# A change to a kernel

A Trainium2 kernel in raw Bass. Each change is traced through the code before it is run; then its result is given, and at the end why.

## The inputs

From the reference program:

~~~python
D_MODEL = 1024
BATCH = 1
SEQ = 512
DEPTH = 1
N_META = 16
HEAD_DIM = 64
SWA_Q_HEADS = D_MODEL // (2 * HEAD_DIM)
SWA_KV_HEADS = max(SWA_Q_HEADS // 4, 1)
SWA_GROUP = SWA_Q_HEADS // SWA_KV_HEADS
FOX_HEADS = D_MODEL // (2 * HEAD_DIM)
SWA_Q_W = SWA_Q_HEADS * HEAD_DIM
SWA_KV_W = SWA_KV_HEADS * HEAD_DIM
FOX_W = FOX_HEADS * HEAD_DIM
D_MIX = SWA_Q_W + FOX_W
OFF_QA = SWA_Q_W
OFF_KA = OFF_QA + SWA_KV_W
OFF_VA = OFF_KA + SWA_KV_W
OFF_QB = OFF_VA + FOX_W
OFF_KB = OFF_QB + FOX_W
OFF_VB = OFF_KB + FOX_W
D_PROJ = OFF_VB + FOX_HEADS
WINDOW = 128
BLOCK = 128
N_BUCKETS = 32
MAX_DISTANCE = 128
D_FF = -(-8 * D_MODEL // (3 * 256)) * 256
EPS = 1e-6
NEG_INF = -1e30
DEPTH_2 = 2
CONF_WIDTH = 512
CONF_KERNEL = 31
SC_WIDTH = 512
SC_KERNEL = 3
MLA_HEADS = 8
QK_NOPE = 64
QK_ROPE = 32
V_HEAD = 64
Q_LORA = 384
KV_LORA = 256
MLA_WIDTH = MLA_HEADS * V_HEAD
ROPE_THETA = 10000.0
Q_BLOCK = 128
N_BRANCH = 3
LN_EPS = 1e-5
RMS_EPS = 1e-6
ADA_SCALE = 0.5
def setup_inputs(seed=0):
    out = dict(first_inputs(seed))
    for name, value in second_inputs(seed + 1).items():
        if name != "x":
            out[name + "_2"] = value
    return out
def setup_inputs(seed=0):
    import zlib
    import numpy as np
    out = dict(_drawn_inputs(seed))
    spreads = {}
    factors = {'sinks': 8.0,
     'b_ada_2': 4.742,
     'conv_a_w_2': 3.335,
     'conv_a_b_2': 8.0,
     'ln_a_g_2': 8.0,
     'ln_a_b_2': 8.0,
     'w_a_out_2': 3.112,
     'q_norm_g_2': 8.0,
     'kv_norm_g_2': 8.0,
     'w_uq_2': 8.0,
     'w_ukv_2': 5.327,
     'w_c_out_2': 5.282}
    for name, (base, spread) in spreads.items():
        noise = np.random.default_rng([zlib.crc32(name.encode()), seed]).standard_normal(out[name].shape)
        drawn = base * np.exp(spread * noise) if base else spread * noise
        out[name] = __import__('jax').numpy.asarray(drawn.astype(out[name].dtype))
    for name, factor in factors.items():
        out[name] = (out[name] * factor).astype(out[name].dtype)
    return out
~~~

## The kernel

This version passes the check below. Parts that the changes do not touch are left out, as marked.

~~~python
import math
from contextlib import ExitStack
import numpy as np
import concourse.bass as bass
from concourse import mybir
ALU = mybir.AluOpType
ACT = mybir.ActivationFunctionType
AX = mybir.AxisListType
F32 = mybir.dt.float32
F32R = mybir.dt.float32r
I32 = mybir.dt.int32
P = 128
T = 512
NM = 16
D = 1024
KD = D // P
DH = 64
HEADS = 8
FF = 2816
KF = FF // P
NB = T // P
LAYERS = 2
CA, TAPS, CB = 512, 31, 3
KC = CA // P
BIG = 1e30
DEEPNORM_ALPHA = (2 * LAYERS) ** 0.25
MLA_SCALE = (64 + 32) ** -0.5
TWO_PI_1 = 6.28125
TWO_PI_2 = float(np.float32(int((2 * math.pi - TWO_PI_1) * 2 ** 20) / 2 ** 20))
TWO_PI_3 = 2 * math.pi - TWO_PI_1 - TWO_PI_2
ROUND = 1.5 * 2 ** 23
SLOT = 2048
NBUF = 3
S_IN, S_OUT, S_GU, S_DOWN = 0, 9, 13, 35
SLOTS1 = 46
L_BANK1 = 3 + 2 + 4 + 4 + 6
L_LAT, L_CG, L_UQ, L_UKV, L_A, L_B, L_M, L_WO = 0, 3, 5, 7, 8, 14, 22, 40
SLOTS2 = 44
N_SLOTS = SLOTS1 + LAYERS * SLOTS2
ROW_W, ROW_M = 384, 272
ROW = ROW_W + ROW_M
V_BADA, V_CAW = 0, 24
V_CAB = V_CAW + KC * TAPS
V_LAG, V_LAB = V_CAB + KC, V_CAB + 2 * KC
V_CBW = V_LAB + KC
V_QG = V_CBW + KC * CB
V_KG = V_QG + 3
V_LG, V_LB = V_KG + 2, V_KG + 2 + KD
NV2 = V_LB + KD
def tri(b):
    return b * (b + 1) // 2
class Tally:
    def __init__(self, base=0):
        self.base, self.n = base, 0
    def add(self, k=1):
        self.n += k
    def val(self, extra=0):
        return self.base + (self.n + extra)
class Fills:
    def __init__(self, base0=0, base1=0):
        self.f = [Tally(base0), Tally(base1)]
    def take(self, b):
        self.f[b].add()
        return self.f[b].val()
class Chain:
    def __init__(self, eng, sem, base=0):
        self.eng, self.sem, self.base, self.n = eng, sem, base, 0
    def mark(self, ins):
        ins.then_inc(self.sem, 1)
        self.n += 1
        return self.n
    def need(self, mark):
        self.eng.wait_ge(self.sem, self.base + mark)
    def link(self, ins):
        self.need(self.mark(ins))
TF1, TF2 = 3 + NB + 1 + 3 + 6 + 6 + KF + KD - 1, 68
FILL1 = (5 + 3 + 4 + 4 + KF + 1, 4 + 3 + 4 + 4 + KF + 1)
FILL2 = 56
EARLY = KD // 2
SQ1, SQ2 = 4 * KD, 5 + 2 * KC + EARLY + KD
SPREADS1 = 4
SQUARES2 = 5 + KC + KD + 2
# ... lines 83 to 88 stand in the diff
S_Q2, S_QA, S_OF, S_OW = 6, 7, 9, 11
Q2_TILES, QA_TILES, OF_TILES = 2, 4, 8
DENSE_STEPS = KD * (Q2_TILES + QA_TILES) + 4 * OF_TILES
FIRST_STEPS = 7
def dense_until(j):
    return FIRST_STEPS + -(-(j + 1) * (DENSE_STEPS - FIRST_STEPS) // BATCHES)
def dense_step(i):
    n1 = KD * (Q2_TILES + QA_TILES)
    if i < n1:
        t = i // KD
        return t, i % KD, KD, S_Q2 + t // 2, t % 2
    t = (i - n1) // 4
    return Q2_TILES + QA_TILES + t, (i - n1) % 4, 4, S_OF + t // 4, t % 4
def tiles_ended(j):
    return [dense_step(i)[0] for i in range(dense_until(j - 1), dense_until(j))
            if dense_step(i)[1] == dense_step(i)[2] - 1]
SPLITS = {j0 + k: (g, k) for j0, g in ((2, 8), (9, 9), (15, 10), (22, 11), (27, 12)) for k in range(4)}
def batch_head(j):
    return 2 * (j // 4) + j % 2
def batch_blocks(j):
    first = j // 2 % 2 == 0
    if j < FOX_BATCHES:
        return (0, 3) if first else (1, 2)
    return (0, 1) if first else (2, 3)
def batch_keys(j, b):
    return NM + P * (b + 1 if j < FOX_BATCHES else min(b, 1) + 1)
def batch_columns(j):
    first, second = batch_blocks(j)
    n1, n2 = batch_keys(j, first), batch_keys(j, second)
    c2 = T - NM if j < FOX_BATCHES and second == 3 else T
    return ((first, n1, 0, 0), (second, n2, c2, n1))
def batch_turned(j):
    first, second = batch_blocks(j)
    if j >= FOX_BATCHES:
        return ((0, 0), (1, 0), (1, 1)) if second == 1 else ((2, 1), (2, 2), (3, 2), (3, 3))
    if second == 3:
        return ((0, 0), (3, 0), (3, 1), (3, 2), (3, 3))
    return ((1, 0), (2, 0), (1, 1), (2, 1), (2, 2))
def program(nc, a, out):
    ctx = ExitStack()
    with ctx:
        base = (nc.sbuf_base + 31) // 32 * 32
        at = [base]
        def sb_at(name, shape, dt, offset):
            assert offset + 4 * int(np.prod(shape[1:])) <= nc.sbuf_usable_end // 32 * 32, name
            return nc.alloc_sbuf_tensor_at(name, shape, dt, offset=offset)
        def sb(name, shape, dt=F32, offset=None):
            if offset is not None:
                at[0] = offset
            t = sb_at(name, shape, dt, at[0])
            at[0] += (4 * int(np.prod(shape[1:])) + 31) // 32 * 32
            return t
        def sem(name):
            return ctx.enter_context(nc.semaphore(name))
        h = sb("h", [P, KD, T])
        o_xh = at[0]
        Xh1 = sb("Xh1", [P, KD, NM + T], F32R)
        Xh = sb_at("Xh", [P, KD, T], F32R, o_xh)
        o_xl = at[0]
        Xl1 = sb("Xl1", [P, KD, NM + T], F32R)
        Xf1 = sb_at("Xf1", [P, KD, NM + T], F32, o_xl)
        Xl = sb_at("Xl", [P, KD, T], F32R, o_xl)
        Xf = sb_at("Xf", [P, KD, T], F32, o_xl)
        o_wlo = at[0]
        w_raw = sb("w_raw", [P, NBUF, SLOT])
        w_lo = sb_at("w_lo", [P, NBUF, SLOT], F32R, o_wlo)
        o_whi = at[0]
        w_hi = sb("w_hi", [P, NBUF, SLOT], F32R)
        ident = sb("ident", [P, P])
        ones = sb("ones", [P, P])
        mask = sb("mask", [P, NM + 384 + P])
        vec1 = sb("vec1", [P, 4 * KD])
        vec2 = sb("vec2", [P, LAYERS, NV2])
        ropec = sb("ropec", [P, 4])
        ada = sb("ada", [P, LAYERS * 24])
        eps = sb("eps", [P, 2])
        pos = sb_at("pos", [P, T], I32, at[0])
        rope_q = sb("rope_q", [P, T])
        o_sq = at[0]
        sq = sb("sq", [P, 2, T])
        acc = sb("acc", [P, T])
        R = sb("R", [P, T])
# ... lines 171 to 257 left out
        sig = sq[:, 0, :]
# ... lines 259 to 282 left out
        ps = ctx.enter_context(nc.psum_tensor("ps", [P, 8 * T], F32))
        def bank(b, n=T, p0=0, p1=P, c0=0):
# ... lines 285 to 302 left out
        bank_read = [sem("bank_read0"), sem("bank_read1")]
        sq_ready = sem("sq_ready")
        sq_added = sem("sq_added")
        sum_full = sem("sum_full")
        diag_done = sem("diag_done")
        r_spread = sem("r_spread")
        mean_added = sem("mean_added")
        mean_full = sem("mean_full")
# ... lines 311 to 316 left out
        rt_done = sem("rt_done")
# ... lines 318 to 387 left out
        h_scaled = sem("h_scaled")
# ... lines 389 to 408 left out
        def _(pool):
# ... lines 410 to 422 left out
            def add_up(n, norm, tiles):
                if not (isinstance(norm, int) and norm == 0):
                    pool.wait_ge(consts_in, 16 * N_CONST)
                    pool.wait_ge(sum_full, norm)
# ... lines 427 to 429 left out
                nc.gpsimd.tensor_tensor(acc[:, :], first, second, ALU.add).then_inc(sq_added, 2)
                for j, (src, ready, count) in enumerate(tiles[2:]):
                    pool.wait_ge(ready, count)
                    pool.wait_ge(sq_added, n + (j + 2))
                    nc.gpsimd.tensor_tensor(acc[:, :], acc[:, :], src, ALU.add).then_inc(sq_added, 1)
            def squares(k0, n, ready):
                return [(sq[:, (k0 + j) % 2, :], sq_ready, ready + (j + 1)) for j in range(n)]
# ... lines 437 to 463 left out
            for L in range(LAYERS):
                n, norm = SQ1 + SQ2 * L, NORM1 + NORM2 * L
                nsq = SQ1 + SQUARES2 * L
# ... lines 467 to 470 left out
                pool.wait_ge(sq_added, n + 5)
# ... lines 472 to 477 left out
                add_up(n + (5 + 2 * KC), norm + 4,
                       [(h[:, j, :], bank_read[j % 2], FILL1[j % 2] + FILL2 * L + (FILL2 - 5 + j // 2 + 1))
                        for j in range(EARLY)])
                add_up(n + (5 + 2 * KC + EARLY), norm + 5, squares(0, KD - 2, nsq + (5 + KC)))
                pool.wait_ge(sum_full, norm + 7)
                pool.sem_inc(sq_added, 2)
        @block.tensor
        def _(pe):
# ... lines 486 to 514 left out
            def sums(norm, n_added):
                pe.wait_ge(sq_added, n_added)
                if not (isinstance(norm, int) and norm == 0):
                    pe.wait_ge(rt_done, norm)
                nc.tensor.matmul(bank(B_ST), ones[:, :], acc[:, :], start=True, stop=True).then_inc(sum_full, 1)
            def token_sums(norm, n_added, late, b):
                pe.wait_ge(sq_added, n_added)
                if norm:
                    pe.wait_ge(rt_done, norm)
                for t in range(NB):
                    last = nc.tensor.matmul(bank(b, 1, c0=t), acc[:, t * P:(t + 1) * P], ones[:, 0:1], start=t == 0,
                                            stop=not late and t == NB - 1)
                for i in late:
                    pe.wait_ge(sq_ready, KD * norm + i + 1)
                    for t in range(NB):
                        last = nc.tensor.matmul(bank(b, 1, c0=t), sq[:, i % 2, t * P:(t + 1) * P], ones[:, 0:1],
                                                start=False, stop=i == KD - 1 and t == NB - 1)
                last.then_inc(sum_full, 1)
# ... lines 533 to 781 left out
                    whi, wlo = w(S_OW + 1, k * T + j * P)
                    last = mm3(bank(j), whi, wlo, oh[4 + k], ol[4 + k], k == 0, k == 3)
                last.then_inc(slot_done if j == 3 else tile_full, 1)
            def two_slots(g, ready, b0, norm=None):
                split_ready(g)
                for k in range(KD):
                    pe.wait_ge(lo_done, ready + k + 1)
                    if norm is not None and k == KD - 1:
                        token_sums(norm, (norm + 1) * KD, (), B_ST)
                    for i in range(4):
                        if i == 2:
                            split_ready(g + 1, k // 2)
                        if norm is not None and k == KD - 1 and i == 3:
                            spread(norm + 1, B_O)
                        whi, wlo = w(g + i // 2, k * 2 * P + i % 2 * P)
                        last = mm3(bank(b0 + i), whi, wlo, Xh[:, k, :], Xl[:, k, :], k == 0, k == KD - 1)
                        if k == KD - 1:
                            last.then_inc(tile_full if i % 2 == 0 else slot_done, 1)
            keep_busy(2, bank(B_O), T)
            token_sums(1, 2 * KD - 1, (KD - 1,), B_ST)
            keep_busy(1, bank(B_O), T)
            spread(2, 5)
            keep_busy(3, bank(B_O), T)
            for b in range(2):
                wait_fill(fills, b)
            two_slots(S_GU, KD, 0, norm=2)
            for b in range(2):
                fills.f[b].add(1)
            for g in range(S_GU + 2, S_DOWN):
                split_ready(g)
                for j in range(2):
                    pe.wait_ge(bank_read[j], fills.f[j].val(-1))
                    fills.take(j)
                    for k in range(KD):
                        whi, wlo = w(g, k * 2 * P + j * P)
                        last = mm3(bank(2 * ((g - S_GU) % 2) + j), whi, wlo, Xh[:, k, :], Xl[:, k, :],
                                   k == 0, k == KD - 1)
                    last.then_inc(tile_full if j == 0 else slot_done, 1)
            def down_bank(j):
                if j in (0, 2):
                    pe.wait_ge(bank_read[0], fills.f[0].val())
                if j == 1:
                    pe.wait_ge(bank_read[1], fills.f[1].val(-1))
                if j in (6, 3):
                    pe.wait_ge(bank_read[1], fills.f[1].val())
            def down_slot(q):
                g = S_DOWN + q
                split_ready(g)
                def product(kk, j):
                    r = 2 * (q % 2) + kk
                    whi, wlo = w(g, kk * D + j * P)
                    return mm3(bank(j), whi, wlo, act_h[:, r, :], act_l[:, r, :],
                               q == 0 and kk == 0, q == KF // 2 - 1 and kk == 1)
                if q < KF // 2 - 1:
                    for kk in range(2):
                        pe.wait_ge(al_done, 2 * q + kk + 1)
                        for j in (4, 5, 7, 0, 1, 2, 6, 3):
                            if q == 0 and kk == 0:
                                down_bank(j)
                            last = product(kk, j)
                    last.then_inc(slot_done, 1)
                else:
                    pe.wait_ge(al_done, 2 * q + 2)
                    for j in range(KD):
                        product(0, j)
                        product(1, j).then_inc(tile_full if j < KD - 1 else slot_done, 1)
            pe.wait_ge(rt_done, 3)
            for q in range(KF // 2):
                down_slot(q)
            for b in range(2):
                fills.take(b)
                wait_fill(fills, b)
                fills.f[b].n -= 1
            token_sums(3, 4 * KD - 2, (KD - 2, KD - 1), 0)
            keep_busy(1, bank(1), T)
            spread(4, 1)
            keep_busy(3, bank(0), T)
            assert (fills.f[0].n, fills.f[1].n) == FILL1, (fills.f[0].n, fills.f[1].n)
            def block_sums(b, src, c, start, stop=False):
                for t in range(2):
# ... lines 862 to 883 stand in the diff
                    for t in range(2):
                        last = nc.tensor.matmul(bank(B_O + c, P, c0=HC * i + P * t), ones[:, :],
                                                tmp[:, i, HC * c + t * P:HC * c + (t + 1) * P], start=True, stop=True)
                last.then_inc(r_spread, 1)
            for L in range(LAYERS):
                fills = Fills(FILL1[0] + FILL2 * L, FILL1[1] + FILL2 * L)
                G = SLOTS1 + SLOTS2 * L
                nsum = NORM1 + NORM2 * L
                nadd = SQ1 + SQ2 * L
                split0 = SP1 - KD + SP2 * L
                if L == 0:
                    for b in range(2):
                        wait_fill(fills, b)
                    split_ready(G)
                    for k in range(KD):
                        pe.wait_ge(x_lo, k + 1)
                        for i in range(4):
                            if i == 2:
                                split_ready(G + 1, k // 2)
                            whi, wlo = w(G + i // 2, k * 2 * P + i % 2 * P)
                            last = mm3(bank(2 + i), whi, wlo, Xh[:, k, :], Xl[:, k, :], k == 0, k == KD - 1)
                            if k == KD - 1:
                                last.then_inc(tile_full if i % 2 == 0 else slot_done, 1)
                else:
                    for b in range(2):
                        fills.take(b)
                    split_ready(G)
                    for c in range(2):
                        cs = slice(HC * c, HC * (c + 1))
# ... lines 913 to 919 stand in the diff
                                if c == 0 and i == 2:
                                    split_ready(G + 1, k // 2)
                                whi, wlo = w(G + i // 2, k * 2 * P + i % 2 * P)
                                last = mm3(bank(2 + i, HC, c0=HC * c), whi, wlo, Xh[:, k, cs], Xl[:, k, cs],
                                           k == 0, k == KD - 1)
                                if c == 1 and k == KD - 1:
                                    last.then_inc(tile_full if i % 2 == 0 else slot_done, 1)
                split_ready(G + 2)
                for j in range(2):
                    fills.f[j].add(2)
                    for k in range(KD):
                        whi, wlo = w(G + 2, k * 2 * P + j * P)
                        last = mm3(bank(LAT_BANK[4 + j]), whi, wlo, Xh[:, k, :], Xl[:, k, :], k == 0, k == KD - 1)
                    last.then_inc(tile_full if j == 0 else slot_done, 1)
                    if j == 0:
                        sums(nsum, nadd + 3)
                pair_slot(G + L_CG, fills)
                sums(nsum + 1, nadd + 5)
                pair_slot(G + (L_CG + 1), fills)
                for s in range(2):
                    g = G + (L_UQ + s)
                    split_ready(g)
                    if s == 0:
                        pe.wait_ge(lo_done, split0 + (KD + 3))
                    for j in range(4):
                        wait_fill(fills, j % 2, 0 if s == 0 and j < 2 else 1)
                        for k in range(3):
                            whi, wlo = w(g, k * 4 * P + j * P)
                            last = mm3(bank(j), whi, wlo, lat_h[:, k, :], lat_l[:, k, :], k == 0, k == 2)
                        last.then_inc(slot_done if j == 3 else tile_full, 1)
                g = G + L_UKV
                split_ready(g)
                pe.wait_ge(lo_done, split0 + (KD + 5))
                for j in range(4):
                    wait_fill(fills, j % 2, 0 if j < 2 else 1)
                    for k in range(2):
                        whi, wlo = w(g, k * 4 * P + j * P)
                        last = mm3(bank(j), whi, wlo, lat_h[:, 3 + k, :], lat_l[:, 3 + k, :], k == 0, k == 1)
                    last.then_inc(tile_full, 1)
                for t in range(NB):
                    wait_fill(fills, t % 2, 1)
                    for k in range(2):
                        whi, wlo = w(g, D + k * T, T)
                        last = mm3(bank(VC_BANK[t]), lat_h[:, 3 + k, t * P:(t + 1) * P], lat_l[:, 3 + k, t * P:(t + 1) * P],
                                   whi, wlo, k == 0, k == 1)
                    last.then_inc(slot_done if t == NB - 1 else tile_full, 1)
                U0 = NB * HEADS * L
                for b in range(2):
                    pe.wait_ge(bank_read[b], fills.f[b].val(-1))
                pe.wait_ge(kpe_spread, L + 1)
                def half_slot(i, j):
                    if j == 0:
                        split_ready(G + (L_A + i))
                    pair_tile(G + (L_A + i), j, fills).then_inc(tile_full if j == 0 else slot_done, 1)
                for hd in range(HEADS):
                    for b in range(NB):
                        if hd:
                            pe.wait_ge(pt2_done, U0 + (NB * (hd - 1) + b + 1))
                        nc.tensor.matmul(bank(2 + b, P * (b + 1)), Q[:, hd, b * P:(b + 1) * P],
                                         K[:, hd, 0:P * (b + 1)], start=True, stop=True).then_inc(s2_full, 1)
                    half_slot(hd, 0)
                    for b in range(NB):
                        pe.wait_ge(p2_done, U0 + (NB * hd + b + 1))
                        for k in range(b + 1):
                            last = nc.tensor.transpose(bank(2 + b, P, c0=P * k),
                                                       Pc[:, P * (tri(b) + k):P * (tri(b) + k + 1)], ident[:, :])
                        last.then_inc(t2_full, 1)
                    half_slot(hd, 1)
                    if hd % 2 == 0:
                        continue
                    pe.wait_ge(pt2_done, U0 + NB * (hd + 1))
                    if hd > 1:
                        pe.wait_ge(t_ready, split0 + (KD + 5 + hd // 2))
                    for b in range(NB):
                        for k in range(b + 1):
                            for e in range(2):
                                last = nc.tensor.matmul(bank(B_O, P, DH * e, DH * (e + 1), c0=P * b),
                                                        Vc[:, k, DH * (hd - 1 + e):DH * (hd + e)],
                                                        PTc[e][:, P * (tri(b) + k):P * (tri(b) + k + 1)],
                                                        start=k == 0, stop=k == b)
                    last.then_inc(pv2_done, 1)
                for s in range(L_A + HEADS, L_M):
                    pair_slot(G + s, fills)
                def y_slot(s, yh, yl, ready, follows=False):
                    split_ready(G + s)
                    for j in range(4):
                        wait_fill(fills, j % 2, 1 if follows or j >= 2 else 0)
                        for k in range(KC):
                            if j == 0:
                                pe.wait_ge(lo_done, split0 + (ready - KC + 1 + k))
                            whi, wlo = w(G + s, k * 4 * P + j * P)
                            last = mm3(bank(j), whi, wlo, yh[:, k, :], yl[:, k, :], k == 0, k == KC - 1)
                        last.then_inc(slot_done if j == 3 else tile_full, 1)
                for br, (yh, yl) in enumerate(((yc_h, yc_l), (yb_h, yb_l))):
                    for half in range(2):
                        s = L_M + 6 * br + 3 * half
                        pair_slot(G + s, fills)
                        pair_slot(G + (s + 1), fills)
                        y_slot(s + 2, yh, yl, KD + 5 + KC * (br + 1))
                for s in range(4):
                    pair_slot(G + (L_M + 12 + s), fills)
                    if s < 2:
                        sums(nsum + (2 + s), nadd + (5 + KC * (s + 1)))
                for s in range(2):
                    y_slot(L_M + 16 + s, ya_h, ya_l, KD + 5 + 3 * KC, s == 1)
                for s in range(4):
                    g = G + (L_WO + s)
                    split_ready(g)
                    if s == 3:
                        continue
                    for j in range(2):
                        wait_fill(fills, j)
                        for k in range(KD):
                            if s == 0 and j == 0:
                                pe.wait_ge(lo_done, split0 + (KD + 5 + 3 * KC + k + 1))
                            if 2 * s + j == EARLY and k == KD - 1:
                                sums(nsum + 4, nadd + (5 + 2 * KC + EARLY))
                            whi, wlo = w(g, k * 2 * P + j * P)
                            last = mm3(bank(j), whi, wlo, Xh[:, k, :], Xl[:, k, :], k == 0, k == KD - 1)
                        last.then_inc(tile_full if j == 0 else slot_done, 1)
                for c in range(2):
                    cs = slice(HC * c, HC * (c + 1))
# ... lines 1042 to 1050 stand in the diff
                        last.then_inc(slot_done if c == 1 and j == 1 else tile_full, 1)
                if L + 1 == LAYERS:
                    half_sums(L, 1)
                    half_spread(L, 1)
                assert fills.f[0].n == FILL2 and fills.f[1].n == FILL2, (fills.f[0].n, fills.f[1].n)
        @block.scalar
        def _(sc):
            def act_(o_, i_, f, **kw):
                return nc.scalar.activation(o_, i_, f, **kw)
            def slot_hi(g, part=None):
                if g >= N_SLOTS:
                    return
                sc.wait_ge(w_landed[g % NBUF], 16 * (g // NBUF + 1))
                if g >= NBUF:
                    sc.wait_ge(slot_done, g - NBUF + 1)
                c = slice(0, SLOT) if part is None else slice(part * SLOT // 4, (part + 1) * SLOT // 4)
                last = act_(w_hi[:, g % NBUF, c], w_raw[:, g % NBUF, c], ACT.Copy)
                last.then_inc(w_hi_done, 4 if part is None else 1)
            def square(src, n, k, width=D):
                if not (isinstance(n, int) and n < 2):
                    sc.wait_ge(sq_added, n - 1)
                act_(sq[:, k % 2, :], src, ACT.Square, scale=width ** -0.5).then_inc(sq_ready, 1)
            def root(norm, e=0):
                sc.wait_ge(sum_full, norm + 1)
                act_(R[:, :], bank(B_ST), ACT.Sqrt, bias=eps[:, e:e + 1]).then_inc(rt_done, 1)
            def hi(dst, n, k, src=None):
                sc.wait_ge(t_ready, n + 1)
                act_(dst, tmp[:, k % 2, :] if src is None else src, ACT.Copy).then_inc(hi_done, 1)
            def full(tf, g, last):
                if last:
                    sc.wait_ge(slot_done, g + 1)
                else:
                    tf.add()
                    sc.wait_ge(tile_full, tf.val())
            tf = Tally()
            sc.dma_start(metaT[:, :, :], a["metaT"]).then_inc(meta_in, 16)
            sc.dma_start(wf[:, :, :], a["wf"]).then_inc(meta_in, 16)
            sc.dma_start(tab[0:32, :], a["rel_bias"]).then_inc(tables_in, 16)
            sc.dma_start(tab[32:33, :], a["outside"]).then_inc(tables_in, 16)
            sc.dma_start(onehot[:, :], a["onehot"]).then_inc(tables_in, 16)
            def bias_row(hd):
                sc.wait_ge(brow_full, hd + 1)
                act_(brow[:, hd, 0:ROW_W], bank(4, ROW_W), ACT.Copy)
                act_(brow[:, hd, ROW_W:ROW], bank(5, ROW_M), ACT.Copy).then_inc(brow_done, 1)
            def token_root(norm, b):
                sc.wait_ge(sum_full, norm + 1)
                act_(rs[:, :], bank(b, NB), ACT.Sqrt, bias=eps[:, 0:1]).then_inc(rt_done, 1)
            sc.wait_ge(init_done, 1)
            act_(warm[:, :], eps[:, 0:1], ACT.Sqrt)
            for j in range(KD):
                sc.wait_ge(x_in[j // 2], 16)
                square(h[:, j, :], j, j)
                if j == 1:
                    sc.wait_ge(meta_in, 32)
                    act_(sqm[:, :, :], metaT[:, :, :], ACT.Square, scale=D ** -0.5).then_inc(meta_sq, 1)
                    act_(wf_hi[:, :, :], wf[:, :, :], ACT.Copy).then_inc(wf_ready, 1)
                if j == 5:
                    sc.wait_ge(meta_full, 1)
                    act_(Rm[:, :], bank(B_O, NM), ACT.Sqrt, bias=eps[:, 0:1]).then_inc(meta_rt, 1)
            slot_hi(0, 0)
            token_root(0, B_ST)
            for part in range(1, 4):
                slot_hi(0, part)
            for j in range(KD):
                hi(Xh1[:, j, :], j, j, Xf1[:, j, :])
            slot_hi(1)
            HALF = (NM + T) // 2
            full(tf, 0, False)
            sc.wait_ge(pads_zero, 5)
            for kv in range(2):
                r = slice(DH * kv, DH * (kv + 1))
                act_(Ka[kv][r, 0:HALF], bank(0, HALF, DH * kv, DH * (kv + 1)), ACT.Copy)
                last = act_(Ka[kv][r, HALF:2 * HALF], bank(1, HALF, DH * kv, DH * (kv + 1)), ACT.Copy)
            last.then_inc(bank_read[0], 1)
            full(tf, 0, True)
            act_(va[:, 0:HALF], bank(2, HALF), ACT.Copy).then_inc(bank_read[1], 1)
            act_(va[:, HALF:2 * HALF], bank(3, HALF), ACT.Copy).then_inc(va_copied, 1)
            slot_hi(2)
            sc.wait_ge(logits_full, 1)
            act_(cum[:, 0:HALF], bank(B_O, HALF, 0, 8), ACT.Copy)
# ... lines 1131 to 1161 left out
            act_(rope_q[:, :], sq[:, 0, :], ACT.Sin).then_inc(rope_done, 1)
# ... lines 1163 to 1231 left out
            for s in range(S_OW, S_GU):
                for j in range(4):
                    full(tf, s, j == 3)
                    n = 4 * (s - S_OW) + j
                    sc.wait_ge(bank_read[j % 2], FILL1[j % 2] - KF - 4 + n // 2)
# ... lines 1237 to 1250 left out
            act_(R[:, :], bank(B_O), ACT.Copy).then_inc(r_copied, 1)
# ... lines 1252 to 1258 left out
            f0, f1 = FILL1[0] - KF, FILL1[1] - KF
# ... lines 1260 to 1268 left out
            sc.wait_ge(bank_read[1], FILL1[1] - 1)
# ... lines 1270 to 1287 left out
            for L in range(LAYERS):
# ... lines 1289 to 1291 left out
                nsum = NORM1 + NORM2 * L
                nadd = SQ1 + SQ2 * L
                b1 = FILL1[1] + FILL2 * L
# ... lines 1295 to 1396 left out
                for s in range(4):
# ... lines 1398 to 1401 left out
                    if s == 0:
                        for t in range(KC):
                            sc.wait_ge(zc_ready, (KC + EARLY) * L + (t + 1))
# ... lines 1405 to 1423 left out
                done = [FILL1[b] + FILL2 * (L + 1) for b in range(2)]
                nq = nadd + (5 + 2 * KC + EARLY)
                def centred_square(j):
                    if j < EARLY:
                        sc.wait_ge(zc_ready, (KC + EARLY) * L + (KC + j + 1))
# ... lines 1429 to 1431 left out
                def half_square(j, c):
                    cs = slice(HC * c, HC * (c + 1))
                    sc.wait_ge(bank_read[j % 2], done[j % 2] - 1 + c)
                    sc.wait_ge(sq_added, nq + (j - 1))
                    act_(sq[:, j % 2, cs], h[:, j, cs], ACT.Square, scale=D ** -0.5).then_inc(sq_ready, 1)
                def half_root(c):
                    sc.wait_ge(var_done, 2 * L + c + 1)
                    act_(rs[:, 2 * c:2 * c + 2], var[:, 2 * c:2 * c + 2], ACT.Sqrt, bias=eps[:, 1:2]).then_inc(rt_done, 1)
# ... lines 1440 to 1476 left out
        def _(ve):
# ... lines 1478 to 1495 left out
            def split(items, n0, k0):
                for i, (pre, _, _) in enumerate(items):
                    if not (isinstance(n0, int) and n0 + i < 2):
                        ve.wait_ge(lo_done, n0 + (i - 1))
                    pre(tmp[:, (k0 + i) % 2, :]).then_inc(t_ready, 1)
                    if i:
                        rest(n0 + (i - 1), k0 + i - 1, items[i - 1][1], items[i - 1][2])
                rest(n0 + (len(items) - 1), k0 + len(items) - 1, items[-1][1], items[-1][2])
            def split_input(pre, n0):
                for j in range(KD):
                    pre(Xf[:, j, :], j).then_inc(t_ready, 1)
                    if j:
                        rest(n0 + (j - 1), 0, Xh[:, j - 1, :], Xl[:, j - 1, :], src=Xf[:, j - 1, :])
                rest(n0 + (KD - 1), 0, Xh[:, KD - 1, :], Xl[:, KD - 1, :], src=Xf[:, KD - 1, :])
            def inv_root(norm):
                ve.wait_ge(rt_done, norm + 1)
                own.link(nc.vector.reciprocal(R[:, :], R[:, :]))
# ... lines 1513 to 1524 left out
            def token_roots(norm):
                ve.wait_ge(rt_done, norm + 1)
# ... lines 1527 to 1530 left out
            for j in range(1, KD):
                ve.wait_ge(sq_ready, j + 1)
                if j == 1:
                    tt(acc[:, :], sq[:, 0, :], sq[:, 1, :], ALU.add).then_inc(sq_added, 2)
# ... lines 1535 to 1537 left out
                else:
                    ve.wait_ge(sq_added, j)
                    tt(acc[:, :], acc[:, :], sq[:, j % 2, :], ALU.add).then_inc(sq_added, 1)
# ... lines 1541 to 1587 left out
            ang, cnt = sq[:, 0, :], sq[:, 1, :]
            ve.wait_ge(pos_in, 16)
            own.link(nc.vector.tensor_copy(R[:, :], pos[:, :]))
            own.link(ts(ang, R[:, :], ropec[:, 0:1], None, ALU.mult))
# ... lines 1592 to 1661 left out
            def add_y_square(j):
                ve.wait_ge(sq_ready, KD + j + 1)
                if j == 1:
                    ve.wait_ge(sum_full, 1)
                    tt(acc[:, :], sq[:, 0, :], sq[:, 1, :], ALU.add).then_inc(sq_added, 2)
                else:
                    ve.wait_ge(sq_added, KD + j)
                    tt(acc[:, :], acc[:, :], sq[:, j % 2, :], ALU.add).then_inc(sq_added, 1)
# ... lines 1670 to 1685 left out
            def add_square(j):
                ve.wait_ge(sq_ready, 2 * KD + j + 1)
                if j == 1:
                    tt(acc[:, :], sq[:, 0, :], sq[:, 1, :], ALU.add).then_inc(sq_added, 2)
                elif j > 1:
                    ve.wait_ge(sq_added, 2 * KD + j)
                    tt(acc[:, :], acc[:, :], sq[:, j % 2, :], ALU.add).then_inc(sq_added, 1)
            token_roots(1)
            ve.sem_inc(sq_added, 1)
# ... lines 1695 to 1721 left out
            for t in range(KF):
                full(tf, S_GU + t, False)
                b = 2 * (t % 2)
                tt(tmp[:, t % 2, :], bank(b), R[:, :], ALU.mult).then_inc(bank_read[0], 1)
# ... lines 1726 to 1728 left out
                own.link(tt(sgate[:, t % 2, :], sgate[:, t % 2, :], R[:, :], ALU.mult))
# ... lines 1730 to 1756 left out
            for j in range(1, KD - 2):
                ve.wait_ge(sq_ready, 3 * KD + j + 1)
                if j == 1:
                    tt(acc[:, :], sq[:, 0, :], sq[:, 1, :], ALU.add).then_inc(sq_added, 2)
                else:
                    ve.wait_ge(sq_added, 3 * KD + j)
                    tt(acc[:, :], acc[:, :], sq[:, j % 2, :], ALU.add).then_inc(sq_added, 1)
# ... lines 1764 to 1774 left out
            ve.sem_inc(sq_added, 2)
# ... lines 1776 to 1788 left out
            for L in range(LAYERS):
# ... lines 1790 to 1793 left out
                nsum = NORM1 + NORM2 * L
                bf = Fills(FILL1[0] + FILL2 * L, FILL1[1] + FILL2 * L)
# ... lines 1796 to 1810 left out
                def latents(norm, j0, j1, g0):
                    inv_root(norm)
                    split([((lambda o_, j=j: stt(o_, lat[:, j, :], vec(L, g0 + j - j0), R[:, :], ALU.mult, ALU.mult)),
# ... lines 1814 to 1956 left out
                for s in range(4):
# ... lines 1958 to 1962 left out
                    if s == 0:
                        ve.wait_ge(sum_full, nsum + 3)
# ... lines 1965 to 1967 left out
                        ve.wait_ge(zc_ready, (KC + EARLY) * L + KC)
                        ve.sem_inc(rt_done, 1)
                    if s == 1:
                        inv_root(nsum + 3)
                        next_lo(L_M + 15)
                        for t in range(KC):
                            tt(cacc[:, t, :], cacc[:, t, :], R[:, :], ALU.mult).then_inc(ln_mid, 1)
# ... lines 1975 to 1984 left out
                for s in range(4):
                    next_lo(L_WO + s + 1)
                    for j in range(2):
# ... lines 1988 to 1990 left out
                        if jj == EARLY:
                            ve.wait_ge(sum_full, nsum + 5)
                            for t in range(KD):
                                ins = stt(h[:, t, :], bank(B_ST), -1.0 / (EARLY * P), h[:, t, :], ALU.mult, ALU.add)
                                if t < EARLY:
                                    ins.then_inc(zc_ready, 1)
                            own.link(ins)
                            ve.sem_inc(rt_done, 1)
# ... lines 1999 to 2003 left out
                        if jj == EARLY + 1:
                            for b in range(2):
                                ve.wait_ge(bank_read[b], bf.f[b].val())
                            tt(R[:, :], h[:, jj - 1, :], h[:, jj, :], ALU.add).then_inc(mean_added, 1)
# ... lines 2008 to 2018 left out
                def half_mean(c):
                    two = slice(2 * c, 2 * c + 2)
                    mean_bank, var_bank = (3, 4) if c == 0 else (0, 1)
                    ve.wait_ge(mean_full, 2 * L + c + 1)
                    own.link(ts(delta[:, two], bank(mean_bank, 2), 1.0 / D, None, ALU.mult))
                    half_diag(0, c, delta)
                    own.link(tt(var[:, two], delta[:, two], delta[:, two], ALU.mult))
                    ve.wait_ge(sum_full, nsum + 6 + c)
                    tt(var[:, two], bank(var_bank, 2), var[:, two], ALU.subtract).then_inc(var_done, 1)
                def half_root(c):
                    two = slice(2 * c, 2 * c + 2)
                    ve.wait_ge(rt_done, nsum + 6 + c)
# ... lines 2031 to 2073 left out
                assert bf.f[0].n == FILL2 and bf.f[1].n == FILL2, (bf.f[0].n, bf.f[1].n)
# ... lines 2075 to 2216 left out
~~~

## The check

Each version is built for the chip and then run in the instruction-level simulator with its race detector on. The run must end, and the outputs must be finite and agree with the reference within bounds. A version can fail by a data race, a semaphore race, a deadlock, NaN or inf, wrong values, a read of memory that it has not written, or a refusal by the build. The simulator fills memory that was never written with NaN and refuses most reads of bytes that still belong to an earlier tile.

## Change 1, to the kernel above

~~~diff
--- before.py
+++ after.py
@@ -83,6 +83,7 @@
 NORM1, NORM2 = 4, 7
 SP1, SP2 = 2 * KD, 5 + 3 * KC + KD
 HC = T // 2
+SUM_STEPS = (1, 2, 4, 5, 6, 7)
 OWN1, OWN2 = 134, 199
 BATCHES = 2 * HEADS * 2
 FOX_BATCHES = BATCHES // 2
@@ -862,22 +863,29 @@
                     last = nc.tensor.matmul(bank(b, 1, c0=t), src[:, HC * c + t * P:HC * c + (t + 1) * P], ones[:, 0:1],
                                             start=start and t == 0, stop=stop and t == 1)
                 return last
+            def half_sum(L, c, i):
+                mean_bank, var_bank = (3, 4) if c == 0 else (0, 1)
+                if i == 0:
+                    pe.wait_ge(mean_added, L + 1)
+                    for b in range(2):
+                        pe.wait_ge(bank_read[b], FILL1[b] + FILL2 * (L + 1) - 2 + 2 * c)
+                    block_sums(mean_bank, R, c, True)
+                if i in (1, 2):
+                    pe.wait_ge(bank_read[i - 1], FILL1[i - 1] + FILL2 * (L + 1) - 1 + c)
+                    last = block_sums(mean_bank, h[:, KD - 3 + i, :], c, False, i == 2)
+                    if i == 2:
+                        last.then_inc(mean_full, 1)
+                if i in (3, 4):
+                    pe.wait_ge(sq_ready, SQ1 + SQUARES2 * (L + 1) - 6 + 2 * c + i)
+                    block_sums(var_bank, sq[:, i - 3, :], c, i == 3)
+                if i == 5:
+                    if c == 0:
+                        pe.wait_ge(sq_added, SQ1 + SQ2 * L + (5 + 2 * KC + EARLY + KD - 2))
+                        pe.wait_ge(rt_done, NORM1 + NORM2 * L + 5)
+                    block_sums(var_bank, acc, c, False, True).then_inc(sum_full, 1)
             def half_sums(L, c):
-                n0, n1 = (FILL1[b] + FILL2 * (L + 1) - 1 + c for b in range(2))
-                mean_bank, var_bank = (3, 4) if c == 0 else (0, 1)
-                pe.wait_ge(mean_added, L + 1)
-                pe.wait_ge(bank_read[0], n0)
-                pe.wait_ge(bank_read[1], n1)
-                block_sums(mean_bank, R, c, True)
-                block_sums(mean_bank, h[:, KD - 2, :], c, False)
-                block_sums(mean_bank, h[:, KD - 1, :], c, False, True).then_inc(mean_full, 1)
-                if c == 0:
-                    pe.wait_ge(sq_added, SQ1 + SQ2 * L + (5 + 2 * KC + EARLY + KD - 2))
-                    pe.wait_ge(rt_done, NORM1 + NORM2 * L + 5)
-                block_sums(var_bank, acc, c, True)
-                pe.wait_ge(sq_ready, SQ1 + SQUARES2 * (L + 1) - 2 + 2 * c)
-                block_sums(var_bank, sq[:, 0, :], c, False)
-                block_sums(var_bank, sq[:, 1, :], c, False, True).then_inc(sum_full, 1)
+                for i in range(6):
+                    half_sum(L, c, i)
             def half_spread(L, c):
                 pe.wait_ge(diag_done, SPREADS1 + 4 * L + 2 * c + 2)
                 for i in range(2):
@@ -913,7 +921,7 @@
                         for k in range(KD):
                             if c == 0 and k == 3:
                                 half_sums(L - 1, 1)
-                            if c == 0 and k == KD - 1:
+                            if c == 0 and k == KD - 3:
                                 half_spread(L - 1, 1)
                             pe.wait_ge(x_lo, KD + KD * c + k + 1)
                             for i in range(4):
@@ -1042,9 +1050,9 @@
                     for j in range(2):
                         wait_fill(fills, j)
                         for k in range(KD):
-                            if c == 1 and j == 0 and k == 5:
-                                half_sums(L, 0)
-                            if c == 1 and j == 1 and k == 3:
+                            if c == 1 and j == 0 and k in SUM_STEPS:
+                                half_sum(L, 0, SUM_STEPS.index(k))
+                            if c == 1 and j == 1 and k == 4:
                                 half_spread(L, 0)
                             whi, wlo = w(g, k * 2 * P + j * P)
                             last = mm3(bank(j, HC, c0=HC * c), whi, wlo, Xh[:, k, cs], Xl[:, k, cs], k == 0, k == KD - 1)
~~~

### Trace

1. Hunks in order.
 - `SUM_STEPS = (1, 2, 4, 5, 6, 7)`: a new module constant.
 - `half_sum(L, c, i)`: `half_sums` cut into six pieces. Banks 3/4 (c=0) or 0/1 (c=1); reads `R`, `h[6]`, `h[7]`, `sq`, `acc`; waits on `mean_added`, `bank_read`, `sq_ready`, `sq_added`, `rt_done`; increments `mean_full`, `sum_full`. `half_sums` now loops over the pieces.
 - In the next layer's first two slots, `half_spread(L - 1, 1)` moves from k=7 to k=5.
 - In the last WO slot, the c=0 sums are spread over k=1,2,4,5,6,7 of c=1, j=0, and `half_spread(L, 0)` moves from k=3 to k=4 of j=1.

2. The constant has six entries, and `SUM_STEPS.index(k)` gives k=1→0, 2→1, 4→2, 5→3, 6→4, 7→5. Every piece is issued once, in order, and k stops at KD-1=7, so none is lost.

3. Piece 0, c=0: the `bank_read[b]` wait falls from end-1 to end-2. The WO stage has three whole fills per parity, then two half fills, five in all. This agrees with `FILL2 - 5 + j // 2 + 1`. So end-2 means output tiles 4 and 5 are drained. Does the piece need more? It reads only `R`, written by `tt(R[:, :], h[:, jj - 1, :], h[:, jj, :], ALU.add).then_inc(mean_added, 1)` at jj=5, which is h[4]+h[5]. `pe.wait_ge(mean_added, L + 1)` covers that write. The drains between end-2 and end-1 are of banks 0 and 1, as `bank(j, HC, c0=HC * c)` shows. None of them reads bank 3, so the lower number takes nothing away.

4. Are banks 3 and 4 otherwise free then? Bank 3 was last filled by `y_slot`, j=3, whose drain precedes the WO drains in the odd `bank_read` count. End-2 therefore includes it. For bank 4, the printed late users are the attention scores and transposes in `bank(2 + b, ...)`. The PE has already waited `pt2_done, U0 + NB * (hd + 1)` at the last head. The tile banks of `pair_slot` are not printed. However, every filling counted in the two `bank_read` semaphores before end-2 is drained by piece 0, which precedes piece 3's first write of bank 4.

5. Piece 0, c=1: -2+2 gives end. This is needed because the mean and variance banks are now 0 and 1, the last drained. Both parities are waited for before the first write to either bank, as in the old order, where n0 and n1 were also end for c=1.

6. Pieces 1 and 2 read `h[:, KD - 3 + i, :]`, so i=1 gives h[6] and i=2 gives h[7]. The waits are `bank_read[0]` and `bank_read[1]` at end-1+c, the counts after half c of tiles 6 and 7. `half_square` reads the same half of h behind `done[j % 2] - 1 + c`, the same number. Parities match: 6 with 0 and 7 with 1.

7. Pieces 3 and 4: the wait is end-6+2c+i on `sq_ready`. With c=0 this is -3 and -2; with c=1 it is -1 and 0. `SQUARES2 = 5 + KC + KD + 2` ends with four half squares. The old waits -2 and 0 held both squares of a half each. The question is whether the first of each pair is tile 6. The calls are in omitted lines. The printed `half_square` waits `sq_added, nq + (j - 1)`, which is nq+5 for tile 6 and nq+6 for tile 7, and `bank_read` by half. That fits 6 before 7, and `sq[:, i - 3, :]` takes slots 0 then 1, matching `j % 2`. The printed increments of `sq_ready` are on Scalar instructions, and the Trainium skill's PSUM page calls that queue strict FIFO with engine-attached updates on completion. An intermediate count is thus met by one specific increment.

8. Piece 5 reads `acc` last. The c=0 waits on `sq_added` and `rt_done` now stand after the var bank's start. Did they guard the bank or sq? The `sq_added` count, nq+6, is the addition of squares 0..5 into acc, so it guards acc, still ahead of acc's read. The `rt_done` count nsum+5 follows `own.link(ins)` after the reads of `bank(B_ST)`. Those reads precede jj=5 on the same queue, so by piece 0's `mean_added` wait they have been passed already: the vector did `own.link(ins)` and then the `R` sum. Bank 4 would be safe even if it were B_ST. For c=1, acc is unchanged since c=0: Pool only does `pool.wait_ge(sum_full, norm + 7)` before a `sem_inc`.

9. Accumulation. `block_sums` starts with `start and t == 0`. The mean group starts at i=0 and the variance group at i=3; the others pass False. Column t=1 lands on cleared bits and overwrites, then accumulates, as the skill's page on PSUM describes for disjoint columns. The interleaved `mm3` writes go to bank 0 (c=1, j=0), while the open groups stand in 3 and 4. For c=1 the pieces run consecutively in banks 0 and 1 while the layer's tiles are in 2 to 5. No start clears a foreign open group. The sum is the same six matmuls plus acc in another order, so only rounding moves.

10. Reuse after reading. `sum_full` is attached to the acc product, issued after the sq products. The skill's TensorE page says matmuls finish in program order, so this increment covers sq and acc reads. `mean_full` stays on the last mean product, covering R and h.

11. Deadlock in the last WO slot. The PE increments nothing between k=1 and k=7 of c=1, j=0 besides `mean_full` and `sum_full`: `last.then_inc` stands after the k loop. All inputs awaited come from fills already issued: c=0 j=0 and j=1 both precede. The old code required all of them at k=5 with the same increments behind it, so the earlier waits at k=1, 2 and 4 ask nothing of later PE work. `sum_full` comes two steps later than before; between them the PE meets only the pieces' own waits, on squares, acc and `rt_done`, which do not hang on `sum_full` of this half.

12. `half_spread(L, 0)` at j=1, k=4 is one step later, with `diag_done` unchanged, after `sum_full`. The (6,1) tile's `tile_full` was already given at the end of j=0. Nothing is starved.

13. `half_spread(L - 1, 1)` at k=5 follows `half_sums(L - 1, 1)` at k=3, so `sum_full` for c=1 is issued. Could the vector need PE steps 5 to 7 to make the diagonal? In that loop the tile products' increments are only under `if c == 1 and k == KD - 1`, so the tile products of steps 5 and 6 release nobody. At k=7 the same wait had to be met with the same releases. It writes `bank(B_O + 1)`, which no tile of steps 5 and 6 (banks 2 to 5) touches if B_O is above them; its value is not printed. tmp is guarded by the same `diag_done` count.

14. Banks 3 and 4 are refilled in the next layer by the c=0 tiles after `pe.wait_ge(x_lo, ...)`; the normalised half 0 depends on `half_mean(0)`, which read both banks. That order is untouched. Operands keep shapes: 128-column stationary slices and `ones[:, 0:1]` into one-column PSUM, as before.

15. Weighing: every count maps to the right tile and half, starts are correct, and no wait is placed ahead of a PE release it needs. The riskiest new access is the read of `sq[:, 0, :]` at the split count end-3, closed by `SQ1 + SQUARES2 * (L + 1) - 6 + 2 * c + i` if tile 6 is squared first, which the printed waits support. The forecast is a pass, with the unseen scalar call order as the remainder.

Verdict before the run: it passes the check (chance of passing: 88 in 100).

### Result

The version passed the check.

## Why change 1 passed

A near version failed with a data race:

~~~text
PsumBankConflict: PSUM bank conflict (core 0): PE WRITE(ps) and the earlier DVE READ(ps) both use PSUM bank 0, partitions 0-31, and nothing orders them: the earlier instruction is DVE instruction #1737 and engine PE is only synchronized with DVE instructions through #1736.
[cut]
~~~

From that version to this one:

~~~diff
--- before.py
+++ after.py
@@ -869,5 +869,5 @@
                     pe.wait_ge(mean_added, L + 1)
                     for b in range(2):
-                        pe.wait_ge(bank_read[b], FILL1[b] + FILL2 * (L + 1) - 2 + c)
+                        pe.wait_ge(bank_read[b], FILL1[b] + FILL2 * (L + 1) - 2 + 2 * c)
                     block_sums(mean_bank, R, c, True)
                 if i in (1, 2):
~~~

The new piece 0 takes its own `bank_read` wait, and its write target changes with c. For c=0 the mean goes to bank 3, so two counts below the end suffice: the `R` sum is held by `mean_added`, and the outstanding drains are of banks 0 and 1. For c=1, `mean_bank, var_bank` are 0 and 1, the banks that the last two half tiles still occupy until DVE has read them. The wait must then be the full end count. `FILL1[b] + FILL2 * (L + 1) - 2 + 2 * c` gives end-2 and end.

The near version wrote `- 2 + c`, which gives end-1 for c=1: the first half's drain is awaited, the second half's is not. The message shows PE writing bank 0 against a DVE read, with PE synchronized one DVE instruction short (#1736 of #1737). That is likely the c=1 `block_sums(mean_bank, R, c, True)` against the last drain of tile 6, one increment short.

The rule that decides, one bank being touched by two engines with nothing ordering them, comes from the message; the Trainium skill's PSUM page says such overlap raises a collision on the chip. The old `half_sums` waited end-1+c before all writes, which is end for c=1.

The trace in hindsight. Step 5 decided it: it computed end for c=1 and tied that to banks 0 and 1; step 3 justified the lower c=0 count. Step 9 has a miscount, "the same six matmuls plus acc": there are six `block_sums` calls with acc included, two matmuls each, so twelve per half. Only the variance group's order changes. Step 7 rested on left-out calls for tile 6 being squared before tile 7, step 4 on unprinted `pair_slot` banks, and step 13 on the unprinted `B_O`. The pass settles these doubts for the simulator's run only.

To carry over. When a block of PE work is cut into pieces with separate waits, and its PSUM bank depends on an index, compute each piece's wait for every index value and check that it, or a wait the PE has passed before it, covers each other engine's last access, read or write, to the bank written there.
